# A change to a kernel

A Trainium2 kernel in raw Bass. Each change is traced through the code before it is run; then its result is given, and at the end why.

## The inputs

From the reference program:

~~~python
D_MODEL = 1024
BATCH = 1
SEQ = 256
DEPTH = 2
CTX_LEN = 256
GRID_W = 64
MLA_HEADS = 8
QK_NOPE_DIM = 64
QK_ROPE_DIM = 32
QK_HEAD_DIM = QK_NOPE_DIM + QK_ROPE_DIM
V_HEAD_DIM = 64
Q_LORA_RANK = 256
KV_LORA_RANK = 128
MLA_OUT = MLA_HEADS * V_HEAD_DIM
CONV_DIM = 512
CONV_K = 3
IN_SPLITS = [Q_LORA_RANK,
             Q_LORA_RANK + KV_LORA_RANK,
             Q_LORA_RANK + KV_LORA_RANK + QK_ROPE_DIM,
             Q_LORA_RANK + KV_LORA_RANK + QK_ROPE_DIM + CONV_DIM,
             Q_LORA_RANK + KV_LORA_RANK + QK_ROPE_DIM + 2 * CONV_DIM]
D_IN = Q_LORA_RANK + KV_LORA_RANK + QK_ROPE_DIM + 3 * CONV_DIM
KV_COL_START = Q_LORA_RANK
KV_COL_END = Q_LORA_RANK + KV_LORA_RANK + QK_ROPE_DIM
MIX_WIDTH = MLA_OUT + CONV_DIM
D_FF = 2816
N_MOD = 9
ROPE_BASE = 10000.0
EPS = 1e-6
Q_BLOCK = 128
ATTN_SCALE = 1.0 / math.sqrt(QK_HEAD_DIM)
DEPTH_2 = 1
D_MIX = D_MODEL
ML_HEADS = 4
ML_HEAD_DIM = 128
ML_WIDTH = ML_HEADS * ML_HEAD_DIM
HG_HEADS = 4
CONV_W = 3
def setup_inputs(seed=0):
    out = dict(first_inputs(seed))
    for name, value in second_inputs(seed + 1).items():
        if name != "x":
            out[name + "_2"] = value
    return out
def setup_inputs(seed=0):
    import zlib
    import numpy as np
    out = dict(_drawn_inputs(seed))
    spreads = {}
    factors = {'ctx': 3.245,
     'b_ada': 3.037,
     'q_norm_w': 8.0,
     'kv_norm_w': 8.0,
     'norm1_w_2': 2.976,
     'mlstm_norm_w_2': 14.704,
     'hgrn_lb_logits_2': 8.0,
     'hgrn_norm_w_2': 3.113,
     'norm2_w_2': 6.541}
    for name, (base, spread) in spreads.items():
        noise = np.random.default_rng([zlib.crc32(name.encode()), seed]).standard_normal(out[name].shape)
        drawn = base * np.exp(spread * noise) if base else spread * noise
        out[name] = __import__('jax').numpy.asarray(drawn.astype(out[name].dtype))
    for name, factor in factors.items():
        out[name] = (out[name] * factor).astype(out[name].dtype)
    return out
~~~

## The kernel

This version passes the check below. Parts that the changes do not touch are left out, as marked.

~~~python
from contextlib import ExitStack
import numpy as np
import concourse.bass as bass
from concourse import mybir
F32 = mybir.dt.float32
F32R = mybir.dt.float32r
U32 = mybir.dt.uint32
ACT = mybir.ActivationFunctionType
ALU = mybir.AluOpType
AX_X = mybir.AxisListType.X
P = 128
D = 1024
KC = D // P
CTX, LAT = 256, 256
T = CTX + LAT
FF = 2816
FC = FF // P
DEPTH = 2
N_MOD, N_MOD_2 = 9, 6
HEADS, NOPE, ROPE, VD = 8, 64, 32, 64
QK = NOPE + ROPE
QR, KVR = 256, 128
CONV = 512
GRID = 64
ROWS = LAT // GRID
EPS = 1e-6
SCALE = QK ** -0.5
# ... lines 28 to 31 left out
N_SCALED = 3
MH = 4
MSCALE = P ** -0.5
# ... lines 35 to 50 left out
CONSTS, N_CONSTS = _columns(
# ... lines 52 to 70 left out
def sums_before(n):
    return sum(conditions(column) for column in COLUMNS[:n])
COND_STEP = 9
def _column_steps():
    steps = {}
    for name, first in (("10", 3), ("20", 2), ("11", 2)):
        for p in range(first, UP):
            steps[f"up{name}", p] = 1 if p == 2 else 2
        for n in range(18):
            steps[f"down{name}", n] = 1
    for n in range(4, 9):
        steps["in0", n] = 1
    steps["up11", COND_STEP - 2], steps["up11", COND_STEP - 1], steps["up11", COND_STEP] = 1, 0, 0
    for p in range(3, 9):
        steps["up21", p] = 1
    return steps
COLUMN_STEPS = _column_steps()
def _order():
    order, sides = [], iter(SIDE_UNITS)
    order += [next(sides) for _ in range(FIRST_SIDES)]
# ... lines 91 to 106 left out
def _columns_behind():
    behind, n = {}, 0
    for unit in ORDER:
# ... lines 110 to 112 left out
        behind[AT[unit]] = list(range(n, n + sum(counts)))
        n += sum(counts)
    assert n == len(COLUMNS) and COLUMNS[sum(len(behind[at]) for at in range(AT["up11", COND_STEP]))] == ("mod", 0)
    return behind
COLUMNS_BEHIND = _columns_behind()
HEAD_STEPS = [("rope", 0), ("rope", 1)] + [(what, j) for j in range(HEADS // 2) for what in ("key", "query")]
# ... lines 119 to 125 stand in the diff
    "ml_o": lambda w, hg: 3 * w, "hg_g": lambda w, hg: hg + 4 * w}
def build_program(nc, stream, columns_in, cond_in, x_in, ctx2_in, params_in, consts_in, out, until=None):
    with ExitStack() as stack:
        def sb(name, shape):
            return stack.enter_context(nc.sbuf_tensor(name, shape, F32))
        raw = [sb(f"raw{s}", [P, KC, UNIT]) for s in range(RING)]
# ... lines 132 to 157 left out
        arena = sb("arena", [P, 2 * FC, T])
        bank = [stack.enter_context(nc.psum_tensor(f"bank{b}", [P, 512], F32)) for b in range(8)]
        sems = {}
        def sem(name):
            if name not in sems:
                sems[name] = stack.enter_context(nc.semaphore(name))
            return sems[name]
# ... lines 165 to 167 left out
        def const(name, a=0, n=None, rows=P):
            first, width = CONSTS[name]
            held, first = (consts, first) if first < EARLY_CONSTS else (late, first - EARLY_CONSTS)
            return held[0:rows, first + a:first + a + (width - a if n is None else n)]
        ident, ones = const("ident"), const("ones")
# ... lines 173 to 190 left out
        OUT_BANK = (2, 3, 6, 7, 0, 1, 2, 3)
        PAIR_BANKS = ((0, 1), (2, 3), (6, 7))
        ROW_BANK, TURN_BANK = 4, 5
        TURNED_BANK = (6, 7, 0, 1)
# ... lines 195 to 207 left out
        def adds_before(name):
            return sum(adds(other) for other, _, _ in NORMS[:NORM_AT[name]])
        def sum_bank(name):
            return bank[6 if name == "norm10" else SUM_BANK]
        def raw_parts(name, kc=KC):
            return (1 if START[name] else 2) * kc + sum((1 if START[other] else 2) * KC for other in DELAYED[:DELAYED.index(name)])
# ... lines 214 to 236 left out
        def diags_before(name):
            return sum((T - t0) // P for other, _, t0 in NORMS[:NORM_AT[name]] if other not in DELAYED)
        def before_updates(update):
            return KC * (UPDATES.index(update) if update in UPDATES else 3 * DEPTH + 1 + BANKED.index(update) - 3 * DEPTH)
        IN_BANK = (0, 1, 2, 3) + (6, 7, 2, 3) * 3
        ROPE_BANK = (4, 0)
# ... lines 243 to 245 left out
        class Chain:
            def __init__(self, engine, name):
                self.engine, self.sem, self.n = engine, sem(name), 0
            def mark(self, instruction):
                self.n += 1
                instruction.then_inc(self.sem, 1)
                return self.n
            def wait(self, n):
                self.engine.wait_ge(self.sem, n)
            def link(self, instruction):
                self.wait(self.mark(instruction))
        def attention_units(t0):
            return [(2 * pair + s, tc, CTX if tc * P < CTX else T)
                    for pair in range(HEADS // 2) for tc in range(t0 // P, T // P) for s in range(2)]
        latent = arena[:, 0:4, :]
        conv_in = arena[:, 4:12, :]
        q_heads, k_heads = arena[:, 12:21, :], arena[:, 21:29, :]
# ... lines 263 to 269 stand in the diff
        k_raw = arena[:, 2:6, :]
        q_ml = arena[:, 6:8, :].rearrange("p a (b t) -> p (a b) t", b=2)
        k_ml, v_hg = arena[:, 8:12, :], arena[:, 16:20, :]
        V1 = P + 1
        arena_row = arena.rearrange("p a t -> p (a t)")
        v_ml = arena_row[:, 38 * T:38 * T + 4 * MH * V1].rearrange("p (c h v) -> p c h v", c=4, h=MH)
        o_gate = arena[:, 20:22, :].rearrange("p a (b t) -> p (a b) t", b=2)
        g_gate = arena[:, 22:24, :].rearrange("p a (b t) -> p (a b) t", b=2)
        q_hg = arena[:, 24:26, :].rearrange("p a (b t) -> p (a b) t", b=2)
        k_hg = [arena[:, 26:30, :], arena[:, 30:34, :]]
        decay = [arena[:, 34:38, :], arena[:, 12:16, :]]
        hg_scores = arena[:, 0:4, :].rearrange("p h (c t) -> p h c t", c=2)
        hg_ctx_scores = arena[:, 4:6, :]
        hg_rows = arena[:, 24:26, :].rearrange("p a (b c v) -> p (a b) c v", b=2, c=2)
        hg_out = arena[:, 16:18, :].rearrange("p a (b t) -> p (a b) t", b=2)
# ... lines 285 to 293 left out
        ml_decay = [arena[:, 26 + 2 * e:28 + 2 * e, :].rearrange("p a (b t) -> p (a b) t", b=2) for e in range(2)]
        ml_weight = [arena[:, 30 + 2 * e:32 + 2 * e, :].rearrange("p a (b t) -> p (a b) t", b=2) for e in range(2)]
        ml_rows = arena[:, 12:14, :].rearrange("p a (b c v) -> p (a b) c v", b=2, c=2)
        ml_out = arena[:, 14:16, :].rearrange("p a (b t) -> p (a b) t", b=2)
# ... lines 298 to 302 left out
        gate_tmp = [arena[:, 2 + j, :] for j in range(3)]
# ... lines 304 to 310 left out
        V_HALVES = [n for n, (name, _) in enumerate(HALVES_B) if name.endswith("_v")]
# ... lines 312 to 314 left out
        raw_b = [[arena[:, 2 * e + part, 0:LAT] for part in range(2)] for e in range(3)]
        acc_b = [[arena[:, 6 + 2 * e + part, 0:LAT] for part in range(2)] for e in range(3)]
        product_b = [arena[:, 12 + e, 0:LAT] for e in range(3)]
        def later(n):
            return not (isinstance(n, int) and n == 0)
        def spread(j, rows):
            return const("ident", j, 1, rows=rows).broadcast_to([rows, P])
        def lat_valid(direction, c):
            if direction == 0:
                return c * P, LAT
            return 0, (c + 1) * P
        def taps(rows, cols):
# ... lines 327 to 342 left out
        def _(sp):
# ... lines 344 to 374 left out
        def _(pe):
            class At:
                half, turned, norms, delayed, biased = 0, 0, 0, 0, 0
# ... lines 378 to 449 left out
            def sum_squares(name):
                n, t0 = NORM_AT[name], START[name]
                pe.wait_ge(sem("side_done"), At.turned)
# ... lines 453 to 458 left out
            def spread_scale(name):
                pe.wait_ge(sem("rinv_ready"), DELAYED.index(name) + 1)
                for tc in range((T - START[name]) // P):
                    last = nc.tensor.matmul(sum_bank(name)[:, tc * P:(tc + 1) * P], norm_rinv[:, tc:tc + 1].broadcast_to([P, P]),
                                            ident, start=True, stop=True, skip_group_check=True)
# ... lines 464 to 515 left out
            def norm_sum(name):
                n, t0 = NORM_AT[name], START[name]
                pe.wait_ge(sem("side_done"), At.turned)
# ... lines 519 to 533 left out
            def swiglu(name, norm, norm_after):
                f, t0 = FFNS.index(name), START[norm]
                operand = normed(t0, OPERAND_AREA[norm])
                def pair(p):
# ... lines 538 to 546 left out
                    if p == 0:
                        _, last = joint_product(accs, [operand] * 2, await_chunk)
# ... lines 549 to 586 left out
                        split_product(bank[OUT_BANK[2 * j + sub]][:, 0:T - t0], At.half, normed(t0), KC, 0, sub == 0)\
                            .then_inc(sem("acc_ready"), 1)
                if norm_after not in DELAYED:
                    norm_sum(norm_after)
            def mla_and_conv(i):
                tag, t0 = f"mix{i}", CTX if i == DEPTH - 1 else 0
                def await_chunk(part, kc):
# ... lines 594 to 605 stand in the diff
                    if n == 6:
                        pe.wait_ge(sem(f"latent_moved{tag}"), 4)
                    if n >= 8:
                        pe.wait_ge(sem(f"conv_moved{tag}"), n - 7)
                    start = 0 if n in (2, 3) else t0
                    if n in (0, 2):
                        raw_unit(f"norm2{i}", n // 2, [bank[IN_BANK[m]][:, 0:T - start] for m in (n, n + 1)], start,
# ... lines 613 to 617 left out
                    split_product(bank[IN_BANK[n]][:, 0:T - start], At.half, normed(start), KC, 0, n % 2 == 0)\
# ... lines 619 to 631 left out
                w_q = flat[0][:, 0:2 * HEADS * QK].rearrange("p (k n) -> p k n", k=2)
                w_k, w_v = flat[1][:, 0:HEADS * NOPE], flat[1][:, HEADS * NOPE:HEADS * (NOPE + VD)]
                pe.wait_ge(sem(f"latent_ready{tag}"), 3)
                for n, (what, j) in enumerate(HEAD_STEPS):
                    acc = bank[IN_BANK[8 + n % 4]]
                    if n < 4:
                        pe.wait_ge(sem(f"conv_u{tag}"), n + 1)
                    elif HEAD_STEPS[n - 4][0] == "key":
# ... lines 640 to 645 stand in the diff
                            some = slice(q * (T // parts), (q + 1) * (T // parts))
                            last = nc.tensor.matmul(acc[:, some], latent[:, 2, j * P:(j + 1) * P], w_v[:, some], start=True, stop=True,
                                                    skip_group_check=True)
                            if j == q == 0:
                                last.then_inc(unit_begun, 1)
                    elif what == "key":
                        last = nc.tensor.matmul(acc[:, :], w_k[:, j * P:(j + 1) * P], latent[:, 2, :], start=True, stop=True)
                    else:
                        block_ = j if what == "query" else HEADS // 2 + j
                        for c in range(2):
                            last = nc.tensor.matmul(acc[:, 0:T - t0], w_q[:, c, block_ * P:(block_ + 1) * P], latent[:, c, t0:],
                                                    start=c == 0, stop=c == 1)
                            if n == c == 0:
                                last.then_inc(unit_begun, 1)
# ... lines 660 to 666 stand in the diff
                units = attention_units(t0)
                for n in range(len(units) + 3):
                    if n < len(units):
                        hd, tc, keys = units[n]
                        if n >= 3:
                            pe.wait_ge(sem(f"exp{tag}"), n - 2)
                        nc.tensor.matmul(bank[SCORE_BANKS[n % 3]][:, 0:keys], q_heads[0:QK, hd, tc * P:(tc + 1) * P],
                                         k_heads[0:QK, hd, 0:keys], start=True, stop=True).then_inc(sem(f"score{tag}"), 1)
                    m = n - 2
                    if 0 <= m < len(units):
# ... lines 677 to 680 left out
                        for c in range(keys // P):
                            last = nc.tensor.transpose(bank[6 + m % 2][:, c * P:(c + 1) * P],
                                                       probs[:, m % 3, c * P:(c + 1) * P], ident)
# ... lines 684 to 700 left out
            def projections():
# ... lines 702 to 705 left out
                gate, first = joint_product([bank[6][:, :], bank[0][:, 0:LAT]], [normed(0), normed(CTX)], await_chunk, 2)
                gate.then_inc(sem("gate_sum"), 1)
                first.then_inc(sem("projection_sum"), 1)
                def turn(n):
# ... lines 710 to 713 left out
                    for c in range(4):
                        last = nc.tensor.transpose(bank[4][:, c * P:(c + 1) * P], squares[:, m % 2, c * P:(c + 1) * P], ident)
# ... lines 716 to 780 left out
                        last = nc.tensor.matmul(bank[2][:, at:at + MH], u_rows[d][:, c * P:(c + 1) * P], const("ident", 0, MH, rows=MH),
                                                start=True, stop=True)
                    for b in range(2):
                        at = 2 * 4 * MH + MH * (2 * d + b)
                        last = nc.tensor.matmul(bank[2][:, at:at + MH], floor_rows[d][:, b * P:(b + 1) * P], const("ident", 0, MH, rows=MH),
                                                start=True, stop=True)
# ... lines 787 to 874 left out
        def _(act):
# ... lines 876 to 886 left out
            def side(b):
# ... lines 888 to 890 left out
                nc.scalar.activation(side_row[:, :], bank[ROW_BANK][:, 0:UNIT], ACT.Copy).then_inc(sem("side_row"), 1)
# ... lines 892 to 909 left out
            def delayed_norm(name, first, second, third):
# ... lines 911 to 918 left out
                nc.scalar.activation(norm_rms[:, 0:(T - t0) // P], sum_bank(name)[:, 0:(T - t0) // P], ACT.Sqrt, bias=const("eps"),
                                     scale=1.0 / D).then_inc(sem("rms_ready"), 1)
# ... lines 921 to 926 left out
                nc.scalar.activation(norm_scale[:, t0:], sum_bank(name)[:, 0:T - t0], ACT.Copy).then_inc(sem("scale_moved"), 1)
# ... lines 928 to 932 left out
                for kc in range(KC + 1):
# ... lines 934 to 936 left out
                    if kc == 5:
                        act.wait_ge(sem("bias_sum"), k + 1)
                        nc.scalar.activation(side_row[:, :], bank[BIAS_BANK][:, 0:UNIT], ACT.Copy).then_inc(sem("bias_row"), 1)
                convert(third, 0)
            def modulate(name, kc):
# ... lines 942 to 947 left out
                if kc > 0:
                    act.wait_ge(sem("h_lat_ready"), h_before(name) + kc)
                    own.wait(own.n - (1 if kc < KC and t0 == 0 else 0))
                    nc.scalar.activation(hi(kc - 1)[:, t0:], scaled[:, (kc - 1) % N_SCALED, t0:], ACT.Copy).then_inc(sem("h_high"), 1)
            def norm(name, squared=0, then=None):
# ... lines 953 to 957 left out
                nc.scalar.activation(norm_rms[:, 0:(T - t0) // P], bank[SUM_BANK][:, 0:(T - t0) // P], ACT.Sqrt, bias=const("eps"),
                                     scale=1.0 / D).then_inc(sem("rms_ready"), 1)
# ... lines 960 to 963 left out
                for kc in range(KC + 1):
# ... lines 965 to 968 left out
                    if kc > 0:
                        act.wait_ge(sem("h_lat_ready"), h_before(name) + kc)
                        own.wait(own.n - (1 if kc < KC and t0 == 0 else 0))
                        nc.scalar.activation(areas[OPERAND_AREA[name]][0](kc - 1)[:, t0:], squares[:, (kc - 1) % 4, t0:], ACT.Copy)\
                            .then_inc(sem("h_high"), 1)
            def swiglu(name, norm_name, norm_after):
# ... lines 975 to 978 left out
                def delayed_silu(p=0):
# ... lines 980 to 983 left out
                    own.wait(own.n)
                    last.then_inc(sem("silu_ready"), 1)
                def high(p, j):
                    act.wait_ge(sem("pair_moved"), p + (UP * f + 4))
                    nc.scalar.activation(hidden_parts(name, p)[0][:, t0:], squares[:, j, t0:], ACT.Copy).then_inc(sem("hidden_high"), 1)
# ... lines 989 to 1036 left out
            def mla_and_conv(i):
                tag, t0 = f"mix{i}", CTX if i == DEPTH - 1 else 0
                delayed_norm(f"norm2{i}", *(AT[f"in{i}", j] for j in range(3)))
                for n in range(16):
# ... lines 1041 to 1048 left out
                    if 4 <= c < 12:
                        act.wait_ge(sem(f"conv_sum{tag}"), c - 3)
                        nc.scalar.activation(conv_in[:, c - 4, t0:], bank[IN_BANK[c]][:, 0:T - t0], ACT.Copy)\
                            .then_inc(sem(f"conv_moved{tag}"), 1)
                    if n == 9:
                        for j, width in ((0, QR), (1, KVR)):
                            first = t0 if j == 0 else 0
                            act.wait_ge(sem(f"latent_norm_sum{tag}"), j + 1)
                            nc.scalar.activation(latent_rms[:, j, first:], bank[j][:, 0:T - first], ACT.Sqrt, bias=const("eps"),
                                                 scale=1.0 / width).then_inc(sem(f"latent_rms{tag}"), 1)
                for n, (what, j) in enumerate(HEAD_STEPS):
                    if what == "key":
                        continue
# ... lines 1062 to 1069 stand in the diff
                    elif what == "query":
                        for s in range(2):
                            nc.scalar.activation(q_heads[0:NOPE, 2 * j + s, t0:], acc[NOPE * s:NOPE * (s + 1), 0:T - t0],
                                                 ACT.Copy, scale=SCALE).then_inc(sem(f"query_moved{tag}"), 1)
                    else:
                        nc.scalar.activation(values[:, j, :], acc[:, :], ACT.Copy).then_inc(sem(f"query_moved{tag}"), 1)
                convert(AT[f"out{i}", 0], 0)
# ... lines 1077 to 1080 left out
                for n in range(len(units) + 2):
                    if n in CONV_STEPS[i]:
                        c = CONV_STEPS[i].index(n)
                        act.wait_ge(sem(f"conv_gated{tag}"), c + 1)
                        nc.scalar.activation(h_hi[:, 4 + c, t0:], squares[:, c, t0:], ACT.Copy).then_inc(sem(f"conv_high{tag}"), 1)
# ... lines 1086 to 1094 left out
                    if m >= 0:
# ... lines 1096 to 1099 left out
                        nc.scalar.activation(probs_turned[:, m % 4, 0:keys], bank[6 + m % 2][:, 0:keys], ACT.Copy)\
                            .then_inc(sem(f"prob_turned_moved{tag}"), 1)
                out_product(f"out{i}", f"norm3{i}", AT[f"up2{i}", 0])
            def gate_rows():
                act.wait_ge(sem("gate_abs"), 1)
                own.link(nc.scalar.activation(gate_tmp[0], gate_tmp[0], ACT.Exp, scale=-1.0))
                nc.scalar.activation(gate_tmp[0], gate_tmp[0], ACT.Ln, bias=const("ones", 0, 1)).then_inc(sem("gate_log"), 1)
            def move(n):
                name, c = HALVES_B[n]
                act.wait_ge(sem("projection_sum"), n + 1)
                acc = bank[n % 4]
                if name == "ml_q":
                    last = nc.scalar.activation(q_raw[:, c, :], acc[:, 0:LAT], ACT.Copy)
                elif name == "ml_k":
                    last = nc.scalar.activation(k_raw[:, c, :], acc[:, :], ACT.Copy)
                elif name in ("hg_zf", "hg_zb"):
                    d = int(name == "hg_zb")
                    own.mark(nc.scalar.activation(decay[d][:, c, :], acc[:, :], ACT.Sigmoid))
                    last = nc.scalar.activation(k_hg[d][:, c, :], acc[:, :], ACT.Sigmoid, scale=-1.0)
                elif name == "hg_q":
                    last = nc.scalar.activation(q_hg[:, c, :], acc[:, 0:LAT], ACT.Silu)
                elif name.endswith("_v"):
# ... lines 1122 to 1124 left out
                    last = nc.scalar.activation(squares[:, m % 2, :], acc[:, :], ACT.Copy)
# ... lines 1126 to 1130 left out
            def projections():
                act.wait_ge(sem("bound_logits"), 1)
                for k in range(2):
                    own.link(nc.scalar.activation(bounds[:, k, :, :], small[:, 56:64].rearrange("p (d c) -> p d c", d=2), ACT.Sigmoid,
                                                  scale=-1.0 if k else 1.0))
                nc.scalar.activation(small[:, 33:34], bounds[:, 0, 0, 0:1], ACT.Copy).then_inc(sem("bounds"), 1)
                for n in range(len(HALVES_B) + 2):
# ... lines 1138 to 1141 left out
                    if n - 2 in V_HALVES:
                        m = V_HALVES.index(n - 2)
                        act.wait_ge(sem("value_turned"), m + 1)
                        target, scale = (v_ml[:, :, m, 0:P], 1.0) if m < 4 else (v_hg[:, :, m % 4 * P:(m % 4 + 1) * P], MSCALE)
# ... lines 1146 to 1149 left out
                    if n in DECAY_STEPS:
                        own.wait(own.n)
                        d, pair = divmod(DECAY_STEPS.index(n), 2)
                        for cc in (2 * pair, 2 * pair + 1):
                            nc.scalar.activation(decay[d][:, cc, :], decay[d][:, cc, :], ACT.Identity, bias=bounds[:, 0, d, cc:cc + 1],
                                                 scale=bounds[:, 1, d, cc:cc + 1]).then_inc(sem("decays"), 1)
                    silu = n - (len(HALVES_B) - 2)
                    if 0 <= silu < 3:
                        act.wait_ge(sem("qk_conv"), 8)
                        what = (q_ml, k_ml[:, 0:2, :], k_ml[:, 2:4, :])[silu]
                        nc.scalar.activation(what, what, ACT.Silu).then_inc(sem("conv_silu"), 1)
            def hgrn():
                def blocks(a, size):
                    return a.rearrange("p h (n two b) -> p h n two b", two=2, b=size)
                for level in range(LEVELS + 1):
# ... lines 1165 to 1170 left out
                    for merged, sources, half_of, what in ((q, hg_queries, (1, 0), "query"), (k, hg_keys, (0, 1), "key")):
                        act.wait_ge(sem(f"hg_{what}_updated"), level + 1)
# ... lines 1173 to 1175 left out
                        own.wait(own.n)
                        last.then_inc(sem(f"hg_{what}_merged"), 1)
                for hd in range(MH):
# ... lines 1179 to 1181 left out
                    nc.scalar.activation(hg_ctx_scores[:, hd % 2, :], bank[hd][:, :], ACT.Copy).then_inc(sem("hg_ctx_moved"), 1)
# ... lines 1183 to 1190 left out
                own.wait(own.n)
                nc.scalar.activation(hg_sums, hg_sums, ACT.Sqrt, bias=const("eps"), scale=1.0 / P).then_inc(sem("hg_rms"), 1)
            def mlstm():
                act.wait_ge(sem("u_cols"), 1)
                nc.scalar.activation(small[:, 40:56], small[:, 40:56], ACT.Exp).then_inc(sem("ml_floor"), 1)
                def decays(n):
# ... lines 1197 to 1207 left out
                    own.wait(own.n)
# ... lines 1209 to 1220 left out
                own.wait(own.n)
                nc.scalar.activation(ml_sums, ml_sums, ACT.Sqrt, bias=const("eps"), scale=1.0 / P).then_inc(sem("ml_rms"), 1)
# ... lines 1223 to 1229 left out
            def num_out(n):
                hd, d = n // 2, n % 2
                if d == 0:
# ... lines 1233 to 1237 left out
                    own.wait(own.n)
# ... lines 1239 to 1244 left out
            def high(part, hd):
                act.wait_ge(sem(f"{part}_gated"), hd + 1)
                source, chunk = (hg_out, hd) if part == "hg" else (ml_out, MH + hd)
                nc.scalar.activation(h_hi[:, chunk, CTX:], source[:, hd, :], ACT.Copy).then_inc(sem("out_high"), 1)
            def conv_ffn():
# ... lines 1250 to 1262 left out
                def high(p, j):
                    act.wait_ge(sem("product_b"), p + 4)
                    nc.scalar.activation(hidden_hi[:, p, CTX:], product_b[j], ACT.Copy).then_inc(sem("hidden_high"), 1)
# ... lines 1266 to 1304 left out
        def _(dve):
# ... lines 1306 to 1314 left out
            def side(b):
# ... lines 1316 to 1318 left out
                turned = bank[TURN_BANK][:, 0:64].rearrange("p (q n c) -> p n q c", q=2, c=2)[:, 0:n]
                bias = param("b_ada0", 2 * j, 2 * n).rearrange("p (n q) -> p n q", q=2).unsqueeze(3).broadcast_to([P, n, 2, 2])
                nc.vector.tensor_tensor(mods[0][:, 2 * j:2 * (j + n), :].rearrange("p (n q) c -> p n q c", q=2),
                                        turned, bias, ALU.add).then_inc(sem("side_done"), 1)
# ... lines 1323 to 1368 left out
            def add_square(name, kc):
# ... lines 1370 to 1372 left out
                nc.vector.tensor_tensor(square_sum[:, t0:], square_sum[:, t0:], squares[:, kc % 4, t0:], ALU.add).then_inc(sem("square_added"), 1)
            def delayed_norm(name, first, second, third):
# ... lines 1375 to 1392 left out
                for kc in range(KC + 2):
# ... lines 1394 to 1398 left out
                    if 1 <= kc <= KC:
                        dve.wait_ge(sem("h_scaled"), before + kc)
                        s, b = modulation(name, kc - 1, 0)
                        target = scaled[:, (kc - 1) % N_SCALED, CTX:]
                        nc.vector.tensor_scalar(target, target, s, b, ALU.mult, ALU.add).then_inc(sem("h_lat_ready"), 1)
# ... lines 1404 to 1417 left out
            def norm(name, then=None):
# ... lines 1419 to 1437 left out
                for kc in range(KC + 2):
                    if kc < KC:
                        if split and kc >= 4:
                            dve.wait_ge(sem("h_ready"), before + kc - 3)
                        target = squares[:, kc % 4, t0:] if split else h[:, kc, t0:]
                        nc.vector.tensor_tensor(target, x[:, kc, t0:], factor, ALU.mult).then_inc(sem("h_scaled"), 1)
                    if 1 <= kc <= KC:
                        dve.wait_ge(sem("h_scaled"), before + kc)
                        s, b = modulation(name, kc - 1, 0)
                        target = squares[:, (kc - 1) % 4, CTX:] if split else h[:, kc - 1, CTX:]
# ... lines 1448 to 1456 left out
            def swiglu(name, norm_name):
# ... lines 1458 to 1467 left out
                def delayed_product(p=0):
# ... lines 1469 to 1474 left out
                    own.wait(own.n)
# ... lines 1476 to 1507 left out
            def update_chunk(name, kc, t0):
                dve.wait_ge(sem("acc_ready"), KC * BANKED.index(name) + kc + 1)
                acc = bank[OUT_BANK[kc]]
# ... lines 1511 to 1559 left out
            def mla_and_conv(i):
                tag, t0 = f"mix{i}", CTX if i == DEPTH - 1 else 0
                def delayed_latents(u=0):
                    dve.wait_ge(sem(f"latent_sum{tag}"), 2 * u + 2)
                    for sub in range(2):
                        c, first = 2 * u + sub, t0 if u == 0 else 0
                        target = latent[:, c, :] if c < 3 else q_heads[:, HEADS, :]
                        own.link(nc.vector.tensor_tensor(target[:, first:], bank[c][:, 0:T - first], norm_scale[:, first:], ALU.mult))
                        dve.wait_ge(sem("bias_moved"), DELAYED.index(f"norm2{i}") + 1)
                        for which, a, b in (((1, 0, CTX),) if first == 0 else ()) + ((0, CTX, T),):
                            last = nc.vector.tensor_scalar(target[:, a:b], target[:, a:b], delayed_bias[u][sub][which], None, ALU.add)
                            own.mark(last) if which else None
                        own.wait(own.n)
                        last.then_inc(sem(f"latent_moved{tag}"), 1)
                def latent_norm(j):
                    first = t0 if j == 0 else 0
                    dve.wait_ge(sem(f"latent_rms{tag}"), j + 1)
                    own.link(nc.vector.reciprocal(latent_rinv[:, j, first:], latent_rms[:, j, first:]))
                    for c, w in ((0, param(f"q_norm{i}", 0, 1)), (1, param(f"q_norm{i}", 1, 1))) if j == 0 else \
                            ((2, param(f"kv_norm{i}")),):
# ... lines 1580 to 1602 stand in the diff
                    nc.vector.tensor_tensor(conv_in[:, 4 + c, t0:], conv_in[:, 4 + c, t0:], bank[IN_BANK[12 + c]][:, 0:T - t0], ALU.mult)\
                        .then_inc(sem(f"conv_u{tag}"), 1)
                delayed_norm(f"norm2{i}", *(AT[f"in{i}", j] for j in range(3)))
                for n in range(17):
                    if n in (2, 3):
                        delayed_latents(n - 2)
                    if 3 < n < 15:
                        convert(AT[f"in{i}", (n + 1) // 2], (n + 1) % 2)
                    columns(f"in{i}", n)
                    if n == 9:
                        rope(0)
                    if n in (10, 12):
                        latent_norm((n - 10) // 2)
# ... lines 1616 to 1627 stand in the diff
                for n in range(len(units) + 3):
                    if n < len(units):
                        keys = units[n][2]
                        dve.wait_ge(sem(f"score{tag}"), n + 1)
                        nc.vector.tensor_reduce(small[:, n % 4:n % 4 + 1], bank[SCORE_BANKS[n % 3]][:, 0:keys],
                                                axis=AX_X, op=ALU.max, negate=True).then_inc(sem(f"negmax{tag}"), 1)
                    m = n - 1
                    if 0 <= m < len(units):
                        keys = units[m][2]
                        dve.wait_ge(sem(f"exp{tag}"), m + 1)
                        own.link(nc.vector.reciprocal(small[:, 16 + m % 4:17 + m % 4], small[:, 8 + m % 4:9 + m % 4]))
# ... lines 1639 to 1641 left out
                    if 0 <= m < len(units) and m % 2:
                        hd, tc, _ = units[m]
# ... lines 1644 to 1646 left out
                        own.link(nc.vector.tensor_copy(high, out_))
# ... lines 1648 to 1661 left out
            def gate_rows(part):
                g, log_f, forward, backward = squares[:, 3, :], gate_tmp[0], gate_tmp[1], gate_tmp[2]
                sums = [forward[0:MH, :], backward[0:MH, :]]
                u_back = arena[0:MH, 43, :]
# ... lines 1666 to 1669 left out
                elif part == 1:
                    dve.wait_ge(sem("gate_log"), 1)
                    own.link(nc.vector.scalar_tensor_tensor(log_f, g, 0.0, log_f, ALU.min, ALU.subtract))
                elif part == 2:
                    own.mark(nc.vector.tensor_copy(sums[0], log_f[32:32 + MH, :]))
                    own.mark(nc.vector.tensor_copy(segments(sums[1], False), segments(log_f[96:96 + MH, :], True)))
                    own.link(nc.vector.tensor_copy(segments(u_back, False), segments(g[64:64 + MH, :], True)))
                elif part == 3:
                    for d in range(2):
                        own.link(nc.vector.tensor_tensor_scan(sums[d], sums[d], sums[d], 0.0, ALU.add, ALU.bypass))
                elif part == 4:
                    own.mark(nc.vector.tensor_tensor(u_rows[0], g[0:MH, :], sums[0], ALU.subtract))
                    own.link(nc.vector.tensor_tensor(u_back, u_back, sums[1], ALU.subtract))
# ... lines 1683 to 1689 left out
                else:
# ... lines 1691 to 1694 left out
                    own.wait(own.n)
                    nc.vector.memset(small[:, 39:40], 0.0).then_inc(sem("gate_rows"), 1)
            def qk_conv(group, c):
# ... lines 1698 to 1700 left out
                for source, target, rows, cols in windows:
                    source, target = (a.rearrange("p (r c) -> p r c", c=cols) for a in (source, target))
# ... lines 1703 to 1718 left out
            def first_queries(d, c):
                dve.wait_ge(sem("projected"), 17 + c)
                own.wait(own.n)
                last = nc.vector.tensor_tensor(hg_queries[d][:, c, :], q_hg[:, c, :], decay[d][:, c, CTX:], ALU.mult)
                own.mark(last)
            def diagonal_keys(c):
                nc.vector.tensor_tensor(hg_diagonal[:, c, :], hg_keys[0][:, c, :], hg_keys[1][:, c, :], ALU.add).then_inc(sem("hg_diagonal"), 1)
# ... lines 1726 to 1728 left out
            def projections():
# ... lines 1730 to 1732 left out
                for n in range(len(HALVES_B) - 1):
# ... lines 1734 to 1748 left out
                    elif n == 34:
                        own.wait(own.n)
                        dve.sem_inc(sem("hg_query_updated"), 1)
                        dve.sem_inc(sem("hg_key_updated"), 1)
            def hgrn():
# ... lines 1754 to 1761 left out
                def update(what, level):
                    size = 1 << level
                    shape = [P, MH, LAT // (2 * size), size]
                    dve.wait_ge(sem(f"hg_{what}_merged"), level + 1)
                    own.wait(own.n)
                    for d in range(2):
                        target, half = (hg_queries[d], 1 - d) if what == "query" else (hg_keys[d], d)
# ... lines 1769 to 1772 left out
                    own.wait(own.n)
                    last.then_inc(sem(f"hg_{what}_updated"), 1)
                def join_totals(level):
                    if level:
                        for what in ("query", "key"):
                            dve.wait_ge(sem(f"hg_{what}_updated"), level + 2)
                        t = hg_totals.rearrange("p d (m two b) -> p (d m) two b", two=2, b=1 << (level - 1))[:, :, :, 0]
                        own.mark(nc.vector.tensor_tensor(t[:, :, 0], t[:, :, 0], t[:, :, 1], ALU.mult))
                def place(n):
                    stage = HG_STAGES[n]
                    dve.wait_ge(sem("hg_product"), n + 1)
                    for c in range(2):
                        scores = bank[4 + 2 * (n % 2) + c][:, :].rearrange("p (h t) -> p h t", h=MH)
                        own.wait(own.n) if n == 0 else None
# ... lines 1787 to 1794 left out
                    own.wait(own.n)
# ... lines 1796 to 1806 left out
            def mlstm():
# ... lines 1808 to 1811 left out
                def mask(n):
# ... lines 1813 to 1822 left out
                    own.wait(own.n)
                    last.then_inc(sem("ml_masked"), 1)
                def weigh(n):
# ... lines 1826 to 1838 left out
                    own.wait(own.n)
# ... lines 1840 to 1847 left out
                def num_out(n):
# ... lines 1849 to 1857 left out
                    if d == 1:
# ... lines 1859 to 1865 left out
                        own.wait(own.n)
                        last.then_inc(sem("ml_moved1"), 1)
                def gated(part, hd):
                    if part == "hg":
                        out_, gate, weight, turned = hg_out, g_gate, "hg_norm", bank[6 + hd // 2][:, hd % 2 * LAT:(hd % 2 + 1) * LAT]
                        dve.wait_ge(sem("hg_turned"), hd // 2 * 2 + 2)
                    else:
                        out_, gate, weight, turned = ml_out, o_gate, "ml_norm", bank[TURNED_BANK[hd]][:, 0:LAT]
                        dve.wait_ge(sem("ml_turned"), hd + 1)
                    nc.vector.scalar_tensor_tensor(out_[:, hd, :], turned, param(weight, hd, 1), gate[:, hd, :], ALU.mult, ALU.mult)                        .then_inc(sem(f"{part}_gated"), 1)
# ... lines 1876 to 1904 left out
            def conv_ffn():
                def convolve(p, j):
                    k = 0
                    dve.wait_ge(sem("up_moved"), p + 4)
                    for tap, (ro, co), (ri, ci) in taps(ROWS, GRID):
                        for part in range(2):
                            source = raw_b[j][part].rearrange("p (r c) -> p r c", c=GRID)
                            acc = acc_b[j][part].rearrange("p (r c) -> p r c", c=GRID)
# ... lines 1913 to 1973 left out
        def _(pool):
            own = Chain(pool, "gpsimd_own")
            def add_squares(name):
                n, t0 = NORM_AT[name], START[name]
                pool.wait_ge(sem("norm_summed"), n) if n else None
                for kc in range(1, ADDED):
# ... lines 1980 to 1983 left out
                    nc.gpsimd.tensor_tensor(square_sum[:, t0:], first, squares[:, kc % 4, t0:], ALU.add).then_inc(sem("square_added"), 1)
            add_squares("norm10")
            for i in range(DEPTH):
# ... lines 1987 to 2001 left out
                pool.wait_ge(sem(f"roped{tag}"), 1)
# ... lines 2003 to 2019 left out
    def put(name, value, rows=P):
# ... lines 2021 to 2044 left out
def lay_consts():
    out = np.zeros((P, N_CONSTS), np.float32)
    def put(name, value, first_row=0):
        first, _ = CONSTS[name]
# ... lines 2049 to 2061 left out
    perm = np.zeros((P, P), np.float32)
# ... lines 2063 to 2074 left out
def lay_stream(a):
    out = np.zeros((N_UNITS, P, KC, UNIT), np.float32)
    def rows(w):
# ... lines 2078 to 2147 left out
~~~

## The check

Each version is built for the chip and then run in the instruction-level simulator with its race detector on. The run must end, and the outputs must be finite and agree with the reference within bounds. A version can fail by a data race, a semaphore race, a deadlock, NaN or inf, wrong values, a read of memory that it has not written, or a refusal by the build. The simulator fills memory that was never written with NaN and refuses most reads of bytes that still belong to an earlier tile.

## Change 1, to the kernel above

~~~diff
--- before.py
+++ after.py
@@ -119,7 +119,7 @@
 HEAD_STEPS += [("value", c) for c in range(T // P)]
 ROPE_ROWS = P // ROPE
 def head_moves(steps, ctx_queries):
-    return sum({"rope": 1 + ROPE_ROWS * ctx_queries, "key": 0, "query": 2, "value": 1}[what] for what, _ in HEAD_STEPS[:steps])
+    return sum({"rope": ROPE_ROWS * ctx_queries, "key": 0, "query": 2, "value": 1}[what] for what, _ in HEAD_STEPS[:steps])
 PROJECTIONS = {
     "ml_q": lambda w, hg: 0, "ml_k": lambda w, hg: w, "hg_zf": lambda w, hg: hg + w, "hg_zb": lambda w, hg: hg + 2 * w,
     "hg_q": lambda w, hg: hg, "ml_v": lambda w, hg: 2 * w, "hg_v": lambda w, hg: hg + 3 * w,
@@ -263,7 +263,7 @@
         values = arena[:, 29:33, :]
         probs, probs_turned = arena[:, 33:36, :], arena[:, 36:40, :]
         latent_rms, latent_rinv = arena[:, 38:40, :], arena[:, 40:42, :]
-        rope_raw, rope_tmp = arena[:, 33, :], arena[:, 42, :]
+        rope_parts, rope_tmp = [arena[:, 33, :], arena[:, 34, :]], arena[:, 42, :]
         SCORE_BANKS = (2, 4, 5)
         CONV_STEPS = [[len(attention_units(t)) * (c + 1) // 4 - 1 for c in range(4)] for t in (0, CTX)]
         q_raw = arena[:, 0:2, :].rearrange("p a (b t) -> p (a b) t", b=2)
@@ -594,12 +594,13 @@
                     pe.wait_ge(sem(part), h_before(f"norm2{i}") + kc + 1)
                 def exchange(r):
                     if r == 0:
-                        target, rows, src = bank[ROPE_BANK[0]][0:QK, 0:LAT], QK, q_heads[0:QK, HEADS, CTX:]
+                        last = nc.tensor.matmul(bank[ROPE_BANK[0]][0:QK, 0:LAT], const("perm", 0, QK, rows=QK), q_heads[0:QK, HEADS, CTX:],
+                                                start=True, stop=True)
                     else:
-                        pe.wait_ge(sem(f"query_moved{tag}"), head_moves(2, t0 == 0))
-                        target, rows, src = bank[ROPE_BANK[1]][:, :], P, rope_raw
-                    nc.tensor.matmul(target, const("perm", 0, rows, rows=rows), src, start=True, stop=True)\
-                        .then_inc(sem(f"exchanged{tag}"), 1)
+                        pe.wait_ge(sem(f"roped{tag}"), 3)
+                        nc.tensor.matmul(bank[ROPE_BANK[1]][:, :], ident, rope_parts[0], start=True, stop=False)
+                        last = nc.tensor.matmul(bank[ROPE_BANK[1]][:, :], const("perm"), rope_parts[1], start=False, stop=True)
+                    last.then_inc(sem(f"exchanged{tag}"), 1)
                 for n in range(16):
                     if n % 2 == 0:
                         full_wait(pe, AT[f"in{i}", n // 2])
@@ -640,6 +641,8 @@
                         pe.wait_ge(sem(f"key_moved{tag}"), 2 * HEAD_STEPS[n - 4][1] + 2)
                     else:
                         pe.wait_ge(sem(f"query_moved{tag}"), head_moves(n - 3, t0 == 0))
+                        if HEAD_STEPS[n - 4][0] == "rope":
+                            pe.wait_ge(sem(f"roped{tag}"), 2 + HEAD_STEPS[n - 4][1])
                     if what == "value":
                         parts = 2 if j == 0 else 1
                         for q in range(parts):
@@ -660,7 +663,7 @@
                     last.then_inc(sem(f"head_sum{tag}"), 1)
                     if n == 3:
                         exchange(1)
-                pe.wait_ge(sem(f"roped{tag}"), 1 + HEADS)
+                pe.wait_ge(sem(f"roped{tag}"), 3 + HEADS)
                 pe.wait_ge(sem(f"key_rope{tag}"), 1)
                 pe.wait_ge(sem(f"key_moved{tag}"), HEADS)
                 pe.wait_ge(sem(f"query_moved{tag}"), head_moves(len(HEAD_STEPS), t0 == 0))
@@ -1062,8 +1065,7 @@
                     act.wait_ge(sem(f"head_sum{tag}"), n + 1)
                     acc = bank[IN_BANK[8 + n % 4]]
                     if what == "rope":
-                        nc.scalar.activation(rope_raw[:, j * LAT:(j + 1) * LAT], acc[:, CTX - t0:T - t0], ACT.Copy, scale=SCALE)\
-                            .then_inc(sem(f"query_moved{tag}"), 1)
+                        act.wait_ge(sem(f"roped{tag}"), 2 + j)
                         for k in range(ROPE_ROWS if t0 == 0 else 0):
                             nc.scalar.activation(q_heads[NOPE:QK, ROPE_ROWS * j + k, 0:CTX], acc[ROPE * k:ROPE * (k + 1), 0:CTX],
                                                  ACT.Copy, scale=SCALE).then_inc(sem(f"query_moved{tag}"), 1)
@@ -1580,23 +1582,26 @@
                         nc.vector.scalar_tensor_tensor(latent[:, c, first:], latent[:, c, first:], w, latent_rinv[:, j, first:],
                                                        ALU.mult, ALU.mult).then_inc(sem(f"latent_ready{tag}"), 1)
                 def rope(r):
-                    R = slice(NOPE, QK) if r == 0 else slice(0, P)
                     dve.wait_ge(sem(f"exchanged{tag}"), r + 1)
-                    n = 1 + r
-                    f = q_heads[R, HEADS:HEADS + 1, CTX:] if r == 0 else rope_raw.rearrange("p (n t) -> p n t", n=n)
-                    cos = const("cos")[R].unsqueeze(1).broadcast_to([R.stop - R.start, n, LAT])
-                    sin = const("sin")[R].unsqueeze(1).broadcast_to([R.stop - R.start, n, LAT])
-                    turned = rope_tmp[R, 0:n * LAT].rearrange("p (n t) -> p n t", n=n)
-                    own.mark(nc.vector.tensor_tensor(turned, bank[ROPE_BANK[r]][R, 0:n * LAT].rearrange("p (n t) -> p n t", n=n), sin, ALU.mult))
-                    own.link(nc.vector.tensor_tensor(f, f, cos, ALU.mult))
                     if r == 0:
+                        R = slice(NOPE, QK)
+                        f, turned = q_heads[R, HEADS, CTX:], rope_tmp[R, 0:LAT]
+                        own.mark(nc.vector.tensor_tensor(turned, bank[ROPE_BANK[0]][R, 0:LAT], const("sin")[R], ALU.mult))
+                        own.link(nc.vector.tensor_tensor(f, f, const("cos")[R], ALU.mult))
                         nc.vector.tensor_tensor(f, f, turned, ALU.add).then_inc(sem(f"roped{tag}"), 1)
                         dve.wait_ge(sem(f"roped{tag}"), 1)
                         return
                     for hd in range(HEADS):
-                        rows, m = slice(ROPE * (hd % ROPE_ROWS), ROPE * (hd % ROPE_ROWS + 1)), hd // ROPE_ROWS
-                        nc.vector.tensor_tensor(q_heads[NOPE:QK, hd, CTX:], f[rows, m, :], turned[rows, m, :], ALU.add)\
-                            .then_inc(sem(f"roped{tag}"), 1)
+                        m, row = divmod(hd, ROPE_ROWS)
+                        nc.vector.tensor_scalar(q_heads[NOPE:QK, hd, CTX:], bank[ROPE_BANK[1]][ROPE * row:ROPE * (row + 1), m * LAT:(m + 1) * LAT],
+                                                SCALE, None, ALU.mult).then_inc(sem(f"roped{tag}"), 1)
+                def rope_products(j):
+                    acc = bank[IN_BANK[8 + j % 4]][:, CTX - t0:T - t0]
+                    dve.wait_ge(sem(f"head_sum{tag}"), j + 1)
+                    own.mark(nc.vector.tensor_tensor(rope_parts[0][:, j * LAT:(j + 1) * LAT], acc, const("cos"), ALU.mult))
+                    last = nc.vector.tensor_tensor(rope_parts[1][:, j * LAT:(j + 1) * LAT], acc, const("sin"), ALU.mult)
+                    own.wait(own.n)
+                    last.then_inc(sem(f"roped{tag}"), 1)
                 def conv_product(c):
                     dve.wait_ge(sem(f"conv_sum{tag}"), 9 + c)
                     dve.wait_ge(sem(f"conv_moved{tag}"), 5 + c)
@@ -1616,12 +1621,14 @@
                     if n >= 13:
                         conv_product(n - 13)
                 for n, (what, j) in enumerate(HEAD_STEPS):
+                    if what == "rope":
+                        rope_products(j)
                     if what == "key":
                         dve.wait_ge(sem(f"head_sum{tag}"), n + 1)
                         for s in range(2):
                             nc.vector.tensor_copy(k_heads[0:NOPE, 2 * j + s, :], bank[IN_BANK[8 + n % 4]][NOPE * s:NOPE * (s + 1), :])\
                                 .then_inc(sem(f"key_moved{tag}"), 1)
-                        if j == 0:
+                        if j == 1:
                             rope(1)
                 convert(AT[f"out{i}", 0], 0)
                 units = attention_units(t0)
~~~

### Trace

1. Hunks in order, without judgement.
   - `head_moves`: a rope step counts `ROPE_ROWS * ctx_queries`, formerly one more.
   - `rope_raw` (arena 33) becomes `rope_parts`, arena 33 and 34. `rope_tmp` stays at 42.
   - PE `exchange(1)`: waits `roped` 3, then two matmuls accumulate into bank 0, `ident` on part 0 and `perm` on part 1.
   - PE head steps: a bank last used by a rope step also needs `roped` 2 or 3.
   - PE before attention: `roped` `3 + HEADS`.
   - ACT rope step: the `rope_raw` copy is gone, and a wait on `roped` 2 + j is added.
   - DVE: `rope(1)` becomes eight scaled copies out of bank 0. New `rope_products(j)`.
   - DVE head loop: calls `rope_products`, and `rope(1)` moves from key 0 to key 1.

2. Constants. HEAD_STEPS is rope0, rope1, key0, query0, key1, query1, key2, query2, key3, query3, value0 to value3: 14 steps. `IN_BANK[8 + n % 4]` gives banks 6, 7, 2, 3, repeating. `ROPE_BANK` is (4, 0).

3. `query_moved` counts. For i=0 (t0=0), ACT makes 4 increments per rope step, 2 per query and 1 per value. `head_moves(1)` = 4, `head_moves(4)` = 10, `head_moves(14)` = 8+8+4 = 20. These match the printed loops. For i=1 (t0=256), rope gives 0, so PE waits for 0 at n=4 and n=5; such a wait is met at once, and the order must come from `roped`.

4. `roped` counts. `rope(0)` makes 1, `rope_products(0)` makes 2, `rope_products(1)` makes 3, and `rope(1)` makes 8 more, 11 in all. PE's last wait is 3+8 = 11. All increments come from DVE in program order. The pool's printed wait for 1 is still met by `rope(0)` first. No threshold can be met by another increment.

5. Could it deadlock?
   - PE n=0 to 3 waits `conv_u` 1 to 4, given by `conv_product` before DVE's head loop.
   - DVE n=0 and 1 wait `head_sum` 1 and 2, then raise `roped` to 3.
   - PE reaches `exchange(1)` after n=3 and finds 3.
   - DVE key0 needs `head_sum` 3, already given; key1 needs `head_sum` 5.
   - PE n=4 needs `roped` 2 and, for i=0, ACT's four moves. ACT's rope j=0 waits only `head_sum` 1 and `roped` 2.
   - `rope(1)` needs `exchanged` 2, issued before PE n=4.
   - PE n=6 needs `key_moved` 2 from key0, earlier on DVE than `rope(1)`.

   There is no cycle.

6. PSUM banks 6 and 7. Do DVE and ACT read one bank together? `act.wait_ge(sem(f"roped{tag}"), 2 + j)` puts ACT behind both products of bank 6 (j=0) and of bank 7 (j=1). While ACT reads 6, DVE reads 7, which is allowed. PE's rewrite of bank 6 at n=4 waits `head_moves(1)` and `roped` 2; of bank 7 at n=5, `head_moves(2)` and `roped` 3. For i=1, ACT reads neither. The ring is covered.

7. Bank 0. Its earlier reader in this block is ACT's `latent_rms` Sqrt at n=9, plus DVE's `delayed_latents`. PE waited `latent_ready` 3 before the head steps, and those latents come through `latent_rms` and the earlier `latent_moved`. The new group opens with `start=True` and closes with `start=False, stop=True`, 128 columns by 512, exactly 2 KiB. DVE's eight copies end at `roped` 11, which PE awaits before attention. Closed.

8. Is `roped` on the second product enough for the first? In `rope_products`, `own.wait(own.n)` stands after `last` in the queue, so the increment does not itself wait for the first product. The Trainium skill's VectorE page says the next DVE op, if it is held, does not start until the pipe empties (one that is not held starts earlier), and warns that this is no visibility fence for a same-engine read. The wait keeps DVE from going on, yet PE could be released by `last`. `delayed_latents` uses the same shape: a marked ctx half, an unmarked latent half, `own.wait(own.n)`, then `last.then_inc`, and its consumers take the whole range. The two products run in one FIFO, are of equal length and have the same start quadrants, and that printed order passes the detector. For j=0 the following `own.wait` also precedes j=1, whose increment makes 3. Only part 0's j=1 half rests on FIFO order, and that form is accepted in this checker.

9. Arena 33 and 34. Who held 34 before? It is outside latent (0:4), conv_in (4:12), q_heads, k_heads and values (29:33), `latent_rms` (38:40) and `latent_rinv` (40:42). Earlier FFN hidden data there is consumed by PE before PE issues `head_sum`, on which DVE waits. Afterwards `probs` 33:36 is written by ACT behind a score, which PE issues after `exchange(1)` in order. `rope_parts` is written for columns 0:256 by j=0 and 256:512 by j=1, so both operands are full before the read.

10. Operand legality. Each product has one PSUM input (`acc`, columns 256:512 or 0:256) and one SBUF table of 256 columns. The scaled copies read PSUM quadrants 0, 32, 64 and 96 and write SBUF partitions 64:96, one input and fp32. The matmul operands are F32 like the old ones. `rope(0)` keeps equal 64-based partitions on its SBUF operands.

11. q_heads. DVE writes rows 64:96, columns CTX onward, heads 0 to 7; ACT writes rows 64:96 only in columns 0:CTX. These are disjoint. SCALE now enters once, through `tensor_scalar`, as the ACT copy that carried it is gone; the ctx copies keep their own SCALE.

12. The arithmetic. Before, latent queries were f·cos + sin·(perm f), the sine of the output row. Now they are f·cos + perm(sin·f), the sine of the source row. These agree if the two rows of a pair hold the same sine and the sign lives in `perm`. They differ if the sign is folded into the sine table. `lay_consts` is left out around `perm`, and the diff does not touch it. `rope(0)` still multiplies after the exchange and is right under either layout, so it does not decide. The printed lines neither show a fault nor exclude one.

13. Weighing. Semaphores, banks, buffers and operands all close. The riskiest new access is PE's read of `rope_parts`, closed by `pe.wait_ge(sem(f"roped{tag}"), 3)`. The remaining doubt is the sign layout of `perm` and `sin`, which would show as wrong values; a pass is forecast.

Verdict before the run: it passes the check (chance of passing: 71 in 100).

### Result

The version passed the check. It also gave the right result on a Trainium2 chip.

## Why change 1 passed

A near version failed with a data race:

~~~text
PsumBankConflict: PSUM bank conflict (core 0): Activation READ(bank6) and the earlier DVE READ(bank6) both use PSUM bank 6, partitions 0-31, and nothing orders them: the earlier instruction is DVE instruction #519 and engine Activation is only synchronized with DVE instructions through #514.
Prior Instruction I-17008 : DVE TensorTensor out=[dt.float32@arena_set+17408:[[22528, 128], [1, 256]]] in=[dt.float32@bank6_set+256:[[512, 128], [1, 256]], dt.float32@consts_set+672:[[929, 128], [1, 256]]] op=AluOpType.mult  update:S[ropedmix0]++1
[cut]
~~~

From that version to this one:

~~~diff
--- before.py
+++ after.py
@@ -1066,4 +1066,5 @@
                     acc = bank[IN_BANK[8 + n % 4]]
                     if what == "rope":
+                        act.wait_ge(sem(f"roped{tag}"), 2 + j)
                         for k in range(ROPE_ROWS if t0 == 0 else 0):
                             nc.scalar.activation(q_heads[NOPE:QK, ROPE_ROWS * j + k, 0:CTX], acc[ROPE * k:ROPE * (k + 1), 0:CTX],
~~~

The easiest place to break is bank 6 at the first rope step of mix0. Both `rope_products(0)` on DVE and the context copies on ACT wait for `head_sum` 1, and both read that bank. DVE reads columns 256 to 511 over all 128 partitions; ACT's first copy reads columns 0 to 255 of partitions 0 to 31. The columns differ, the bank and quadrant do not.

`act.wait_ge(sem(f"roped{tag}"), 2 + j)` holds ACT until `roped` is 2, an increment carried by the sine product. The near version lacks only this line. Its message names I-17008, whose output at arena+17408 is block 34 (34 × 512), `rope_parts[1]`, with input bank6+256 and update `ropedmix0`. ACT was synchronized only through DVE #514, and that product is #519. The ACT read it names is likely the k = 0 copy.

The rule is in the message and on the Trainium skill's PSUM page: two engines on one bank and quadrant must be ordered, reads against reads included. The kernel before the change had no DVE read here; ACT did both the raw copy and the context copies. PE's rewrite of bank 6 is held by `head_moves` and by its own `roped` wait.

The trace in hindsight. The forecast was right, and step 6 decided it: it asked whether DVE and ACT read one bank together and closed that with the added line.

Step 8 is false in "Only part 0's j=1 half rests on FIFO order". In mix0 ACT's j=0 context copies are released at `roped` 2, carried by the j=0 sine product, so the j=0 cosine product's read of bank 6 rests on the same order; two first products do, not one. PE at n=4 does not rest on it for j=0: it has already waited for `roped` 3 in `exchange(1)`, an increment that stands behind the j=0 `own.wait`.

Step 9's account of earlier FFN data rested on left-out lines. Step 12 rested on the left-out `lay_consts`; the right result on the simulator and the chip settles its sign doubt, and the simulator's pass shows that the detector accepts step 8's order.

To carry over. When a change moves part of a PSUM bank's evacuation to a second engine, check that a semaphore orders the two engines' reads of the same bank and quadrant, even where the columns are disjoint and both only read.
